# Hybrid transformer step: differential attention, convolution branch, squared-ReLU MLP, final norm

A Trainium2 kernel in Tile, and a series of changes to it. Each change is traced through the code, then its result is given.

The kernel transposes and normalises 1056 token rows, runs the `w_in` products with attention and convolution work interleaved, adds the `w_out` products to the residual, and ends with a squared-ReLU MLP and a final norm. In the `w_in`, `w_out` and MLP products the matrix engine multiplies each operand as a high and a low float32r part; the scalar, vector and GpSimd engines make those parts, the first two empty PSUM, and DMA moves weights and scratch. In the MLP, `b_sums` and `to_x` build sums of activation quarters, and `up_s` and `up_steps` combine seven products per 256-column weight block. Tiles come from tagged pools such as `act[0]`, `act[1]`, `q2`, `wq` and `psF`, and a tile that finds every slot of its tag taken waits until an earlier tile of that tag has had its last access. Recorded data dependencies and these slot waits order the engines.

## The kernel

This version passes the check below. Parts that the changes do not touch are left out, as marked.

~~~python
from collections import deque
from contextlib import ExitStack
import concourse.bass as bass
import concourse.tile as tile
from concourse import mybir
from concourse._compat import with_exitstack
F32 = mybir.dt.float32
F32R = mybir.dt.float32r
AF = mybir.ActivationFunctionType
ALU = mybir.AluOpType
AX = mybir.AxisListType
P = 128
D = 1024
KC = D // P
NT = 1024
NS = 32
TOK = NT + NS
H = 4
HD = 64
VD = 128
WB = 512
DFF = 4096
CW = 31
PAD = CW - 1
EPS = 1e-6
BIG = 1e30
LAM_INIT = 0.2
HT, GW = TOK // 2, TOK // 4
GRP = ((0, 256), (256, 272), (528, 272), (800, 256))
TT = [(P * j, P) for j in range(8)] + [(NT, NS)]
XSET = ((0, 1), (2, 3, 4), (5, 6), (7, 8))
AGRP = ((0, 384), (384, 384), (768, 288))
ORDER, ATT_RATE = "a0b1cd23", 3
LN_RATE, LN_AT, TAIL_RATE = 2, 69, 1
C_ID, C_SC, C_M, C_CUT, C_J, C_OH, C_SS, C_END = 0, 128, 192, 194, 0, 128, 512, 640
@with_exitstack
def hybrid_step(ctx: ExitStack, tc: tile.TileContext, t):
    nc = tc.nc
    PS = bass.MemoryType.PSUM
    cp = ctx.enter_context(tc.tile_pool(name="cp", bufs=1))
    bigp = ctx.enter_context(tc.tile_pool(name="bigp", bufs=8))
    tTp = ctx.enter_context(tc.tile_pool(name="tTp", bufs=2))
    act = [ctx.enter_context(tc.tile_pool(name=f"act{i}", bufs=4)) for i in range(2)]
    pps = ExitStack()
    psS = pps.enter_context(tc.tile_pool(name="psS", bufs=2, space=PS))
    psM = pps.enter_context(tc.tile_pool(name="psM", bufs=2, space=PS))
    psT = pps.enter_context(tc.tile_pool(name="psT", bufs=2, space=PS))
    dram = ctx.enter_context(tc.tile_pool(name="dram", bufs=1, space=bass.MemoryType.DRAM))
# ... lines 49 to 52 left out
    def split(pool, raw, kc, n, eng=None):
        hi = pool.tile([P, kc, n], F32R, tag="whi", name="whi")
        nc.scalar.activation(hi[:], raw, AF.Copy)
        lo = pool.tile([P, kc, n], F32R, tag="wlo", name="wlo")
        (eng or nc.vector).tensor_tensor(lo[:], raw, hi[:].bitcast(F32), ALU.subtract)
        return hi, lo
    def load_block(w, c0, ks=range(KC), eng=None, early=False):
        r = {}
        rp, rt = (tTp, "tT") if early else (rawp, "raw")
        for q in range(0, len(ks), 4):
            kk = ks[q : q + 4]
            n = len(kk)
            raw = rp.tile([P, 4, P], F32, tag=rt, name="raw")
            dma(raw[:, :n], w[P * kk[0] : P * kk[0] + P * n, c0 : c0 + P].rearrange("(c p) n -> p c n", p=P))
            hi, lo = split(wp, raw[:, :n], n, P, eng)
            for c, k in enumerate(kk):
                r[k] = (hi[:, c, :], lo[:, c, :])
        return r
    def products(out, w, ks, cols, xh, xl, k_outer=False):
        seq = [(a, b, k) for a, b in ((0, xh), (0, xl), (1, xh)) for k in ks]
        if k_outer:
            seq.sort(key=lambda e: ks.index(e[2]))
        for i, (a, b, k) in enumerate(seq):
            nc.tensor.matmul(out, w[k][a][:, cols], b[k], start=i == 0, stop=i == len(seq) - 1)
    bg = deque()
    def tick(n):
        for _ in range(n):
            if bg:
                bg.popleft()()
    cst = cp.tile([P, C_CUT], F32, tag="cst", name="cst")
    mhalf = cp.tile([P, 4], F32, tag="mhalf", name="mhalf")
    ones = cp.tile([P, 1], F32, tag="ones", name="ones")
# ... lines 85 to 87 left out
    def act_tiles(nm):
        return [
            [[act[th].tile([P, 4, HT], F32R, tag="q", name=f"{nm}{p}{kh}{th}") for th in range(2)] for kh in range(2)]
            for p in "hl"
        ]
    def act_groups(hi, lo):
        return [
            [[a[k // 4][c0 // HT][:, k % 4, c0 % HT : c0 % HT + n] for k in range(KC)] for a in (hi, lo)]
            for c0, n in GRP
        ]
    def act_cols(a, k, c0, n):
        r = []
        for th in range(2):
            b0, b1 = max(c0, HT * th), min(c0 + n, HT * th + HT)
            if b0 < b1:
                r.append((a[k // 4][th][:, k % 4, b0 - HT * th : b1 - HT * th], b0 - c0, b1 - b0))
        return r
    x2 = [None] * KC
    ph1 = ExitStack()
    accp = ph1.enter_context(tc.tile_pool(name="accp", bufs=1))
    up_ = ph1.enter_context(tc.tile_pool(name="up", bufs=2))
    w4 = ph1.enter_context(tc.tile_pool(name="w4", bufs=5))
    w2 = ph1.enter_context(tc.tile_pool(name="w2", bufs=4))
    vp = ph1.enter_context(tc.tile_pool(name="vp", bufs=2))
    ldp = ph1.enter_context(tc.tile_pool(name="ldp", bufs=2))
    stp = ph1.enter_context(tc.tile_pool(name="stp", bufs=2))
    d0p = ph1.enter_context(tc.tile_pool(name="d0p", bufs=1))
    rawp = ph1.enter_context(tc.tile_pool(name="rawp", bufs=2))
    wp = ph1.enter_context(tc.tile_pool(name="wp", bufs=4))
    sm = ph1.enter_context(tc.tile_pool(name="sm", bufs=4))
    def small_params():
        cs2 = tTp.tile([P, C_END], F32, tag="tT", name="cs2")
        dma(cs2[:], t["cst2"])
        rows = tTp.tile([P, 640], F32, tag="tT", name="rows")
# ... lines 122 to 127 left out
        st = ldp.tile([P, WB], F32, tag="ld", name="st")
        dma(st[0:PAD, :], t["state_conv"][0, 0])
        ps = psT.tile([P, 512], F32, tag="tp", name="pprm")
# ... lines 131 to 134 left out
        pcol = cp.tile([P, 21], F32, tag="pcol", name="pcol")
# ... lines 136 to 138 left out
        wdw = cp.tile([P, 4, 48], F32, tag="wdw", name="wdw")
# ... lines 140 to 144 left out
        st2 = cp.tile([P, 4, 32], F32, tag="st2", name="st2")
# ... lines 146 to 148 left out
        lq = w2.tile([P, 4, HD], F32, tag="w2", name="lq")
        for i, nm in enumerate(("lambda_q1", "lambda_k1", "lambda_q2", "lambda_k2")):
            dma(lq[:, i, :], t[nm].broadcast_to([P, HD]))
        ld = sm.tile([P, 4], F32, tag="ld", name="ld", bufs=1)
# ... lines 153 to 157 left out
        neglam = cp.tile([P, 2], F32, tag="neglam", name="neglam")
# ... lines 159 to 163 left out
        rb = sm.tile([32, H], F32, tag="rb", name="rb", bufs=1)
        dma(rb[:], t["rel_bias"])
        pb = psT.tile([P, 512], F32, tag="tp", name="pbv")
        nc.tensor.matmul(pb[0:H, 0:384], rb[:], cs2[0:32, C_OH : C_OH + 384], start=True, stop=True)
        bv = w2.tile([H, 384], F32, tag="w2", name="bv")
        nc.vector.tensor_copy(bv[:], pb[0:H, 0:384])
        bvd = dram.tile([H, 384], F32, tag="bvd", name="bvd")
        dma(bvd[:], bv[:])
        hk = w4.tile([P, H, 256], F32, tag="w4", name="hk")
        hs = w2.tile([64, 2, 160], F32, tag="w2", name="hs")
# ... lines 174 to 179 left out
        nbd = dram.tile([H, P, 256], F32, tag="nbd", name="nbd")
        for h2 in range(2):
            pn = psT.tile([P, 512], F32, tag="tp", name="pn")
            nc.tensor.matmul(
                pn[:], cs2[:, C_J : C_J + P], hk[:, 2 * h2 : 2 * h2 + 2, :].rearrange("p h k -> p (h k)"),
                start=True, stop=True,
            )
            nb = w2.tile([P, 2, 256], F32, tag="w2", name="nb")
# ... lines 188 to 190 left out
        pn = psT.tile([P, 512], F32, tag="tp", name="pn2")
        nc.tensor.matmul(
            pn[:, 0:320], cs2[0:64, C_SS : C_SS + P], hs[:].rearrange("p h k -> p (h k)"), start=True, stop=True
        )
        sb = w2.tile([P, 2, 160], F32, tag="w2", name="sb")
        nc.vector.tensor_copy(sb[:].rearrange("p h k -> p (h k)"), pn[:, 0:320])
        sbd = dram.tile([P, 2, 160], F32, tag="sbd", name="sbd")
# ... lines 198 to 200 left out
    hx = act_groups(hTh, hTl)
    xts = {}
    def x_load(j):
        c0, n = TT[j]
        xts[j] = w4.tile([P, D], F32, tag="w4", name="xt")
        dma(xts[j][:n], x_p[c0 : c0 + n] if n == P else x_s)
    XT = []
    xTd = dram.tile([P, KC, TOK], F32, tag="xTd", name="xTd")
    rss = {}
    def x_stat(j):
        c0, n = TT[j]
        ss = sm.tile([P, 1], F32, tag="ss", name="ss")
        if j < 2:
            nc.vector.tensor_tensor_reduce(
                ac[:n, j % 4, 0:D], xts[j][:n], xts[j][:n], 1.0, 0.0, ALU.mult, ALU.add, ss[:n]
            )
        else:
            nc.scalar.activation(ac[:n, j % 4, 0:D], xts[j][:n], AF.Square, accum_out=ss[:n])
        rss[j] = sm.tile([P, 1], F32, tag="rs", name="rs")
        nc.vector.tensor_scalar(rss[j][:n], ss[:n], 1.0 / D, EPS, ALU.mult, ALU.add)
        nc.gpsimd.tensor_tensor(rss[j][:n], rss[j][:n], mhalf[:n, 0:1], ALU.pow)
    def x_group(g):
        tiles = XSET[g]
        c0 = TT[tiles[0]][0]
        w = sum(TT[j][1] for j in tiles)
        for k in range(0, KC, 2):
            ps = psS.tile([P, 2, 512], F32, tag="S", name="pst")
            for kk in range(2):
                for j in tiles:
                    t0, n = TT[j]
                    nc.tensor.transpose(
                        ps[:, kk, t0 - c0 : t0 - c0 + n], xts[j][:n, P * (k + kk) : P * (k + kk) + P], ident[:n, :n]
                    )
            for kk in range(2):
                if g == 0:
                    XT.append(bigp.tile([P, TOK], F32, tag="big", name="xT"))
                nc.scalar.activation(XT[k + kk][:, c0 : c0 + w], ps[:, kk, 0:w], AF.Copy)
        pr = psT.tile([P, 512], F32, tag="tp", name="prx")
        for j in tiles:
            t0, n = TT[j]
            nc.tensor.matmul(
                pr[:, t0 - c0 : t0 - c0 + n], rss[j][:n].to_broadcast([n, P]), ident[:n, :n], start=True, stop=True
            )
        for k in range(KC):
            hf = w2.tile([P, 512], F32, tag="w2", name="hfx")[:, 0:w]
            nc.vector.scalar_tensor_tensor(
                hf, XT[k][:, c0 : c0 + w], g1c[:, k : k + 1], pr[:, 0:w], ALU.mult, ALU.mult
            )
            for (hi, o, n), (lo, _, _) in zip(act_cols(hTh, k, c0, w), act_cols(hTl, k, c0, w)):
                nc.scalar.activation(hi, hf[:, o : o + n], AF.Copy)
                nc.vector.tensor_tensor(lo, hf[:, o : o + n], hi.bitcast(F32), ALU.subtract)
            if g == 3:
                dma(xTd[:, k, :], XT[k][:])
# ... lines 254 to 259 left out
    def dense(w, kind, ix, g, k_outer=False):
        c0, n = GRP[g]
        pt = psM.tile([P, 512], F32, tag="mm", name="pm")
        ps = pt[:, 0:n]
        products(ps, w, range(KC), slice(0, P), *hx[g], k_outer=k_outer)
        if kind == "b":
            if g == 0:
                u2s[ix] = up_.tile([P, 1116], F32, tag="u2", name="u2")
# ... lines 268 to 280 left out
        elif kind == "q":
            if g == 0:
                kq["q", ix] = kq_tiles()
                qbs[ix] = vp.tile([P, 2, NS], F32, tag="qb", name="qb", bufs=3)
# ... lines 285 to 295 left out
        else:
            if g == 0:
                tT[kind, ix] = tTp.tile([P, TOK], F32, tag="tT", name="tT")
            nc.scalar.activation(tT[kind, ix][:, c0 : c0 + n], ps, AF.Copy)
    def natural(src, ps, half):
        for s in range(4):
            c0 = 512 * half + P * s
            nc.tensor.transpose(ps[:, P * s : P * s + P], src[:, c0 : c0 + P], ident)
    def kq_tiles():
        return [bigp.tile([P, TOK], F32R, tag="big", name=nm) for nm in ("kqh", "kql")]
    def kq_split(src):
        hi, lo = kq_tiles()
        nc.scalar.activation(hi[:, 0:NT], src[:, 0:NT], AF.Copy)
        nc.vector.tensor_tensor(lo[:, 0:NT], src[:, 0:NT], hi[:, 0:NT].bitcast(F32), ALU.subtract)
        return hi, lo
    late = deque()
    def k_out(ix, kT, half):
        ps = psM.tile([P, 512], F32, tag="mm", name="pk")
        st = stp.tile([P, 4, P], F32, tag="st", name="stk")
        if half < 2:
            natural(kT, ps, half)
            nc.scalar.activation(st[:].rearrange("p j d -> p (j d)"), ps[:], AF.Copy)
            dma(t["o_k_prompt"][0, 0, 512 * half : 512 * half + 512, ix, :].rearrange("(j p) d -> p j d", p=P), st[:])
        else:
            nc.tensor.transpose(ps[0:NS, 0:P], kT[:, NT:TOK], ident)
            nc.scalar.activation(st[0:NS, 0, :], ps[0:NS, 0:P], AF.Copy)
            dma(t["o_k_sample"][0, 0, :, ix, :], st[0:NS, 0, :])
    def dense_end(kind, ix):
        if kind == "a":
# ... lines 325 to 327 left out
            ps = psM.tile([P, 512], F32, tag="mm", name="pco")
            nc.tensor.transpose(ps[0:PAD, 0:P], u2[:, 1024:1054], ident)
            nc.tensor.transpose(ps[0:PAD, P : 2 * P], u2[:, 1086:1116], ident)
            co = stp.tile([32, 256], F32, tag="st", name="co")
# ... lines 332 to 343 left out
        elif kind == "k":
            kT = tT.pop(("k", ix))
            kq["k", ix] = kq_split(kT)
            kns[ix] = vp.tile([P, NS], F32, tag="kns", name="kns", bufs=3)
            nc.vector.tensor_copy(kns[ix][:], kT[:, NT:TOK])
            late.extend([lambda half=half: k_out(ix, kT, half) for half in range(3)])
        elif kind == "v":
            vT = tT.pop(("v", ix))
            nbs[ix] = vp.tile([P, 256], F32, tag="nb", name="nb")
            dma(nbs[ix][:], nbd[ix])
            Vh[ix] = vp.tile([P, 8, P], F32, tag="V", name="V")
            for half in range(2):
                ps = psM.tile([P, 512], F32, tag="mm", name="pv")
                natural(vT, ps, half)
                nc.scalar.activation(Vh[ix][:, 4 * half : 4 * half + 4, :], ps[:].rearrange("p (j d) -> p j d", j=4), AF.Copy)
            ps = psM.tile([P, 512], F32, tag="mm", name="pv2")
            nc.tensor.transpose(ps[0:NS, 0:P], vT[:, NT:TOK], ident)
            vn[ix] = vp.tile([NS, P], F32, tag="vn", name="vn")
# ... lines 362 to 364 left out
    NY, NE = 543, 558
    d0s = {}
    def conv_step(cb, j):
# ... lines 368 to 374 left out
        elif j == 16:
            d0s[cb] = d0p.tile([P, NE], F32, tag="d0", name="d0")
# ... lines 377 to 390 left out
    def ln_tile(j):
        c0, n = TT[j]
        a0 = c0 if n == P else 1054
        ps = psM.tile([P, 4, P], F32, tag="mm", name="pln")
        for cb in (3, 2, 1, 0):
            nc.tensor.transpose(ps[:n, cb, :], acc[cb][:, a0 : a0 + n], ident)
        yn[j] = ac[:, :, c0 : c0 + P] if n == P else up_.tile([P, 4, P], F32, tag="u2", name="yn")
        y = yn[j]
        nc.scalar.activation(y[:n], ps[:n], AF.Copy)
        st = sm.tile([P, 6], F32, tag="st6", name="st6")
        nc.vector.bn_stats(st[:n], y[:n])
        mv = sm.tile([P, 2], F32, tag="mv", name="mv")
        nc.vector.bn_aggr(mv[:n], st[:n])
        rs = sm.tile([P, 2], F32, tag="rsl", name="rsl")
# ... lines 405 to 408 left out
    def ln_back(g, cb):
        c0, w = AGRP[g]
        ps = psM.tile([P, 512], F32, tag="mm", name="plb")
        for j in range(3 * g, 3 * g + 3):
            t0, n = TT[j]
            nc.tensor.transpose(ps[:, t0 - c0 : t0 - c0 + n], yn[j][:n, cb, :], ident[:n, :n])
        th = stp.tile([P, 384], F32, tag="st", name="thc")
        gs, bs = pcol[:, 4 + cb : 5 + cb], pcol[:, 8 + cb : 9 + cb]
        nc.scalar.activation(th[:, :w], ps[:, :w], AF.Tanh, scale=gs, bias=bs)
        z2 = acc[cb][:, c0 : c0 + w]
        nc.scalar.activation(z2, ps[:, :w], AF.Identity, scale=gs, bias=bs)
        nc.vector.scalar_tensor_tensor(z2, th[:, :w], 1.0, z2, ALU.add, ALU.mult)
    def to_cat(kc, c0, n, src):
        for (hi, o, m), (lo, _, _) in zip(act_cols(cath, kc, c0, n), act_cols(catl, kc, c0, n)):
            nc.scalar.activation(hi, src[:, o : o + m], AF.Copy)
            nc.vector.tensor_tensor(lo, src[:, o : o + m], hi.bitcast(F32), ALU.subtract)
    spilled = {}
    pend = []
    ascr = dram.tile([P, 2, H, TOK], F32, tag="ascr", name="ascr")
    def att_scores(h, i, s0):
# ... lines 429 to 432 left out
        mn = sm.tile([P, 4], F32, tag="mn", name="mn")
        s1 = sm.tile([P, 2], F32, tag="s1", name="s1")
        if i < 4:
            st = psS.tile([P, 2, 512], F32, tag="S", name="ps")
            sc = [st[:, m, 0:nk] for m in range(2)]
        else:
            sc = [psS.tile([P, 1024], F32, tag="S", name="ps")[:, 0:nk] for m in range(2)]
# ... lines 440 to 451 left out
        for m in range(2):
# ... lines 453 to 458 left out
            if i >= 4 or m == 0:
                pt = w4.tile([P, 1024], F32, tag="w4", name="p")
# ... lines 461 to 470 left out
    def att_values(h, i, a, o, ss):
        nb_ = i + 1
        aT = w4.tile([P, 1024], F32, tag="w4", name="aT") if i >= 4 else w2.tile([P, 512], F32, tag="w2", name="aT")
        for j0 in range(0, nb_, 4):
            j1 = min(nb_, j0 + 4)
            ps = psT.tile([P, 512], F32, tag="tp", name="pat")
# ... lines 477 to 479 left out
        po = psT.tile([P, P], F32, tag="tp", name="po")
# ... lines 481 to 484 left out
    def sub_norm(h, g, o, ss, n, nb_, s0, gc):
        rs = sm.tile([P, 3], F32, tag="rsq" if s0 is not None else "rss", name="rsq", bufs=2)
        if s0 is None:
            nc.vector.tensor_scalar(rs[:n, :nb_], ss[:n, :nb_], 1.0 / VD, EPS, ALU.mult, ALU.add)
        else:
            nc.vector.scalar_tensor_tensor(rs[:, :nb_], s0[:, :nb_], EPS, s0[:, :nb_], ALU.mult, ALU.mult)
            nc.vector.scalar_tensor_tensor(rs[:, :nb_], ss[:, :nb_], 1.0 / VD, rs[:, :nb_], ALU.mult, ALU.add)
        nc.gpsimd.tensor_tensor(rs[:n, :nb_], rs[:n, :nb_], mhalf[:n, :nb_], ALU.pow)
        nc.vector.tensor_tensor(
            o[:n, :nb_, :], o[:n, :nb_, :], rs[:n, :nb_].unsqueeze(2).to_broadcast([n, nb_, P]), ALU.mult
        )
        return lambda: sub_norm_out(h, g, o, n, nb_, s0, gc)
    def sub_norm_out(h, g, o, n, nb_, s0, gc):
        ps = psT.tile([P, 512], F32, tag="tp", name="pot")
# ... lines 499 to 504 left out
        for hc, sl, c, m in parts:
            c0, src = AGRP[g][0] + c, ps[:, sl]
            if cath is None:
                his = [(w2.tile([P, 384], F32R, tag="w2", name="ahi")[:, 0:m], 0, m)]
                los = [(w2.tile([P, 384], F32R, tag="w2", name="alo")[:, 0:m], 0, m)]
# ... lines 510 to 543 left out
    def sample_scores(pr, half, hh):
        ck = t["cache_k"][0, 0]
        if half == 0 and hh == 0:
            ssc[pr] = w4.tile([P, TOK], F32, tag="w4", name="psm")
        h = 2 * pr + hh
        kn = ldp.tile([P, 4, P], F32, tag="ld", name="kn")
        dma(kn[:], ck[512 * half : 512 * half + 512, h, :].rearrange("(j p) d -> p j d", p=P))
        pk = psT.tile([P, 512], F32, tag="tp", name="pkc")
        for s in range(4):
            nc.tensor.transpose(pk[:, P * s : P * s + P], kn[:, s, :], ident)
        kc = w2.tile([P, 512], F32, tag="w2", name="kc")
        nc.scalar.activation(kc[:], pk[:], AF.Copy)
        r = slice(64 * hh, 64 * hh + 64)
        ps = psT.tile([P, 512], F32, tag="tp", name="pss")
# ... lines 558 to 560 left out
    def sample_softmax(pr):
        p = ssc.pop(pr)
        pn = psT.tile([P, 512], F32, tag="tp", name="psn")
# ... lines 564 to 567 left out
        sb = ldp.tile([P, 160], F32, tag="ld", name="sb")
        dma(sb[:], sbd[:, pr, :])
        mn = sm.tile([P, 1], F32, tag="mns", name="mns", bufs=1)
# ... lines 571 to 573 left out
        s = sm.tile([P, 4], F32, tag="ssm", name="ssm", bufs=1)
        nc.scalar.activation(p[:], p[:], AF.Exp, bias=mn[:, 0:1], scale=-1.0, accum_out=s[:, 0:1])
        nc.vector.reciprocal(s[:, 3:4], s[:, 0:1])
        misc = w2.tile([P, 384], F32, tag="w2", name="misc")
# ... lines 578 to 580 left out
    def sample_combine(pr):
        p, misc, cf = sat[pr]
        pt = psT.tile([P, 512], F32, tag="tp", name="pst2")
        for j in range(8):
            nc.tensor.matmul(pt[:, 64 * j : 64 * j + 64], p[:, P * j : P * j + P], cf, start=True, stop=True)
        aT = w2.tile([P, 512], F32, tag="w2", name="aTs")
        nc.scalar.activation(aT[:], pt[:], AF.Copy)
        sat[pr] = aT, misc
        pt2 = psT.tile([P, 512], F32, tag="tp", name="pst3")
        nc.tensor.matmul(pt2[0:NS, 0:64], p[:, 1024:TOK], cf, start=True, stop=True)
        nc.scalar.activation(misc[0:NS, 64:128], pt2[0:NS, 0:64], AF.Copy)
    sss = {}
    def sample_values(pr, hh):
# ... lines 594 to 597 left out
        if hh == 0:
            sss[pr] = sm.tile([P, 3], F32, tag="sss", name="sss", bufs=1)
        ss = sss[pr]
        h = 2 * pr + hh
        po = psT.tile([P, P], F32, tag="tp", name="pso")
        for half in range(2):
            vc = ldp.tile([P, 4, P], F32, tag="ld", name="vc")
# ... lines 605 to 618 left out
    def resid(ob):
        if ob in (4, 5):
            x2[ob] = tTp.tile([P, TOK], F32, tag="tT", name="x2")
        else:
            x2[ob] = bigp.tile([P, TOK], F32, tag="big", name="x2")
        dma(x2[ob][:], xTd[:, ob, :])
# ... lines 625 to 627 left out
    def scores(h, i):
        g = i // 3
        if i % 3 == 0:
            s0s[h, g] = sm.tile([P, 3], F32, tag="s0", name="s0")
        cur[h, i] = att_scores(h, i, s0s[h, g][:, i % 3 : i % 3 + 1])
    def unit(h, i):
# ... lines 634 to 638 left out
        if i % 3 == 0:
            os_[h, g] = (
                w2.tile([P, 3, P], F32, tag="w2", name="o"), sm.tile([P, 3], F32, tag="ssq", name="ssq")
            )
        o, ss = os_[h, g]
        att_values(h, i, cur.pop((h, i)), o[:, i % 3, :], ss[:, i % 3 : i % 3 + 1])
        flush()
        if i in (2, 5, 7):
            pend.append(sub_norm(h, g, o, ss, P, i % 3 + 1, s0s[h, g], 0))
    def flush():
        while pend:
            pend.pop(0)()
    def att_tick(n):
        for _ in range(n):
            if att:
                att.popleft()()
            if smp:
                smp.popleft()()
    A0, B0 = 1536, 2048
    kqv = lambda h: [(512 + P * h, "k", h), (P * h, "q", h), (1024 + P * h, "v", h)]
    glu = lambda c: [(B0 + P * c, "b", c), (A0 + P * c, "a", c)]
    blocks = []
    for c in ORDER:
        blocks += kqv(int(c)) if c.isdigit() else glu("abcd".index(c))
    cath = catl = None
    ac = accp.tile([P, 4, 1088], F32, tag="acc", name="ac")
    acc = [ac[:, cb, :] for cb in range(4)]
    x_load(0)
    dma(cst[:], t["cst"])
    g1r = stp.tile([KC, P], F32, tag="st", name="g1r")
    dma(g1r[:], t["ln1_g"].rearrange("o (r p) -> (o r) p", p=P))
    x_load(1)
    ws = [load_block(w_in, blocks[0][0], eng=nc.gpsimd)]
    pg = psT.tile([P, 512], F32, tag="tp", name="pg")
    nc.tensor.transpose(pg[:, 0:KC], g1r[:], ident[0:KC, 0:KC])
    g1c = cp.tile([P, KC], F32, tag="g1c", name="g1c")
    nc.vector.tensor_copy(g1c[:], pg[:, 0:KC])
    for j in XSET[0]:
        x_stat(j)
    x_group(0)
    ws.append(load_block(w_in, blocks[1][0], eng=nc.gpsimd, early=True))
    for g in range(4):
        if g < 3:
            for j in XSET[g + 1]:
                x_load(j)
                x_stat(j)
            x_group(g + 1)
        if g == 3:
            pcol, wdw, st2, neglam, nbd, sbd = small_params()
        for n in range(2):
            dense(ws[n], blocks[n][1], blocks[n][2], g, k_outer=True)
    for n in range(2):
        dense_end(blocks[n][1], blocks[n][2])
    nw = load_block(w_in, blocks[2][0], eng=nc.gpsimd)
    quota = 0.0
    for n in range(2, len(blocks)):
        _, kind, ix = blocks[n]
        w = nw
        if n + 1 < len(blocks):
            nw = load_block(w_in, blocks[n + 1][0], eng=nc.gpsimd)
        quota = min(quota + ATT_RATE, len(att) + 0.99)
        att_tick(int(quota))
        quota -= int(quota)
        for g in range(4):
            dense(w, kind, ix, g)
            if late:
                late.popleft()()
            if 4 * n + g >= LN_AT:
                tick(LN_RATE)
# ... lines 708 to 725 left out
    def out_part(ob, w, ks, gs=range(4), k_outer=True):
        for g in gs:
            c0, n = GRP[g]
            pt = psM.tile([P, 512], F32, tag="mm", name="pm")
            products(pt[:, 0:n], w, ks, slice(0, P), *cx[g], k_outer=k_outer)
            xs = x2[ob][:, c0 : c0 + n]
            nc.vector.tensor_tensor(xs, pt[:, 0:n], xs, ALU.add)
    while len(att) > 7:
        att_tick(1)
        tick(TAIL_RATE)
    flush()
    from_scratch()
    PARTS = [0, 1], [4, 5, 6, 7], [2, 3]
    def part(i, ob):
        out_part(ob, load_block(w_out, P * ob, PARTS[i], eng=nc.gpsimd), PARTS[i])
    for o2 in range(0, 6, 2):
        w = {}
        for ob in (o2, o2 + 1):
            resid(ob)
            w[ob] = load_block(w_out, P * ob, PARTS[0], eng=nc.gpsimd)
        for gs in ((0, 1), (2, 3)):
            for ob in (o2, o2 + 1):
                out_part(ob, w[ob], PARTS[0], gs)
    tick(len(bg))
    while att or smp:
        att_tick(1)
    flush()
# ... lines 753 to 759 left out
    sm2 = ctx.enter_context(tc.tile_pool(name="sm2", bufs=2, side="right"))
    ph2 = ExitStack()
    wq = ctx.enter_context(tc.tile_pool(name="wq", bufs=14, reuse_waits="tile"))
    q2 = ctx.enter_context(tc.tile_pool(name="q2", bufs=8, reuse_waits="tile"))
    sqp = ph2.enter_context(tc.tile_pool(name="sqp", bufs=2, reuse_waits="tile"))
    ssacc = bigp.tile([P, TOK], F32, tag="big", name="ssacc")
    def quad(pool, nm, dt=F32):
        return pool.tile([P, 4, HT], dt, tag="q", name=nm)
    def split_to(raw, hi, lo):
        nc.scalar.activation(hi, raw, AF.Copy)
        nc.vector.tensor_tensor(lo, raw, hi.bitcast(F32), ALU.subtract)
        return hi, lo
    def w_tile(nm, dt=F32R):
        return wq.tile([P, 4, P], dt, tag="w", name=nm)
    def w_raw(w, r0, c0, n=4):
        raw = w_tile("wraw", F32)[:, 0:n, :]
        dma(raw, w[r0 : r0 + P * n, c0 : c0 + P].rearrange("(c p) n -> p c n", p=P))
        return raw
    def w_split(raw):
        if raw.shape[1] == 2:
            both = w_tile("wboth")
            return split_to(raw, both[:, 0:2, :], both[:, 2:4, :])
        return split_to(raw, w_tile("whi")[:], w_tile("wlo")[:])
    B = [[quad(q2, f"B{kh}{th}") for th in range(2)] for kh in range(2)]
    Bs = [[quad(q2, f"B{kh}0{p}", F32R) for p in "hl"] for kh in range(2)]
    def rows_in(ob, c0, n):
        xs = x2[ob][:, c0 : c0 + n]
        if ob == 0:
            nc.scalar.activation(ssacc[:, c0 : c0 + n], xs, AF.Square)
        else:
            sq = sqp.tile([P, 272], F32, tag="sq", name="sq2")[:, 0:n]
            nc.scalar.activation(sq, xs, AF.Square)
            nc.gpsimd.tensor_tensor(ssacc[:, c0 : c0 + n], ssacc[:, c0 : c0 + n], sq, ALU.add)
        kh, k, th, s = ob // 4, ob % 4, c0 // HT, slice(c0 % HT, c0 % HT + n)
        nc.scalar.activation(B[kh][th][:, k, s], xs, AF.Copy, scale=pcol[:, 12 + ob : 13 + ob])
        if th == 0:
            split_to(B[kh][0][:, k, s], Bs[kh][0][:, k, s], Bs[kh][1][:, k, s])
    T = {}
    def b_sums(g):
        s = slice(GW * g, GW * g + GW)
        sub = lambda o, a, b: nc.vector.tensor_tensor(o[:, :, s], a, b, ALU.subtract)
        if g == 0:
            for i in (1, 2, 4):
                T[i] = quad(act[0], f"T{i}")
        sub(T[1], B[0][1][:, :, s], B[0][0][:, :, s])
        sub(T[2], B[1][1][:, :, s], T[1][:, :, s])
        sub(B[0][1], B[1][1][:, :, s], B[0][1][:, :, s])
        sub(T[4], B[1][0][:, :, s], T[2][:, :, s])
# ... lines 808 to 817 left out
    x2d = dram.tile([P, KC, TOK], F32, tag="x2d", name="x2d")
    def spill(th):
        for ob in (0, 1, 2, 3, 6, 7, 4, 5):
            dma(x2d[:, ob, HT * th : HT * th + HT], x2[ob][:, HT * th : HT * th + HT])
    ups_a = {}
    def up_a(p):
        ups_a[p] = [w_split(w_raw(w_up, 512 * kh, 256 * p)) for kh in range(2)]
    for c0, n in GRP:
        for ob in range(3):
            rows_in(ob, c0, n)
    for g in range(4):
        for ob in range(3, KC):
            ps = psM.tile([P, 512], F32, tag="mm", name="pw")
            c0, w = GRP[g]
            v = ps[:, 0:w]
            products(v, wo[ob], PARTS[2] if ob < 6 else [4, 5, 6, 7, 0, 1, 2, 3], slice(0, P), *cx[g])
            xs = x2[ob][:, c0 : c0 + w]
            nc.vector.tensor_tensor(xs, v, xs, ALU.add)
            rows_in(ob, c0, w)
        if g == 1:
            spill(0)
        if g == 2:
            up_a(0)
            b_sums(0)
    pps.close()
    psF = ctx.enter_context(tc.tile_pool(name="psF", bufs=4, space=PS, reuse_waits="tile"))
    NP_, NPRE = DFF // 256, 5
    ud = dram.tile([7, NP_, P, HT], F32, tag="ud", name="ud")
    def acc_tile():
        return psF.tile([P, 2, 512], F32, tag="f", name="pf")
    def mm1(out, w, b, c0, n, first):
        seq = [(w[i], b[j], k) for i, j in ((0, 0), (0, 1), (1, 0)) for k in range(4)]
        for i, (wi, bj, k) in enumerate(seq):
            nc.tensor.matmul(
                out, wi[:, k, :], bj[:, k, c0 : c0 + n],
                start=first and i == 0, stop=i == len(seq) - 1, skip_group_check=not first,
            )
    def mm(ps, w, b, first):
        for hb in range(2):
            mm1(ps[:, hb, 0:GW], w, b, GW * hb, GW, first)
        return ps[:, :, 0:GW]
    def halves(x):
        return x.rearrange("p (b n) -> p b n", b=2)
    def relu2(dst, src):
        nc.scalar.activation(dst, src, AF.Relu)
        nc.scalar.activation(dst, dst, AF.Square)
    praw = {}
    def up_load(p, pool):
        praw[p] = pool.tile([P, 4, HT], F32, tag="q", name="praw").rearrange("p k n -> p (k n)")[:, 0:2048].rearrange(
            "p (k n) -> p k n", k=8
        )
        dma(praw[p], w_up[:, 256 * p : 256 * p + 256].rearrange("(k p) n -> p k n", p=P))
    def up_parts(p):
        raw = praw.pop(p)
        a11, a12, a21, a22 = [raw[:, 4 * kh : 4 * kh + 4, P * m : P * m + P] for m in range(2) for kh in range(2)]
        s1, s3 = a21, []
        tt = nc.vector.tensor_tensor
        def part(i):
            if i == 6:
                s3.append(w_tile("s3", F32)[:])
                tt(s3[0], a11, a21, ALU.subtract)
                tt(s1, a21, a22, ALU.add)
                tt(a11, s1, a11, ALU.subtract)
            if i == 3:
                tt(a12, a12, a11, ALU.subtract)
            return {1: a11, 6: a11, 2: a12, 7: s3 and s3[0], 5: s1, 4: a22, 3: a12}[i]
        return part
    def up_s(p, first):
        part = up_parts(p)
        r = {i: w_split(part(i)) for i in ((1, 6, 2, 7, 5, 3, 4) if first else (6, 7, 5, 3, 4))}
        if first:
            ups_a[p] = [r[1], r[2]]
        return [r[i] for i in (6, 7, 5, 3, 4)]
    BX = {n: tuple(x[:] for x in Bs[n - 1]) for n in (1, 2)}
    slot0 = {}
    def store(p, j, t, n=2):
        dma(ud[j : j + n, p].rearrange("j p n -> p j n"), t[:, 0:n, :])
    def up_p1(p):
        ps = acc_tile()
        v = mm(ps, ups_a[p][0], BX[1], True)
        t = slot0[p] = bigp.tile([P, 2, HT], F32, tag="big", name="o0")
        nc.scalar.activation(halves(t[:, 1, :]), v, AF.Copy)
        return ps
    def up_p2(p, ps, u11=None):
        u11 = halves(slot0[p][:, 0, :] if u11 is None else u11)
        nc.scalar.activation(u11, mm(ps, ups_a.pop(p)[1], BX[2], False), AF.Relu)
        nc.scalar.activation(u11, u11, AF.Square)
    def up_steps(p, ws, ps1):
        t0 = slot0.pop(p)
        u11, p1 = t0[:, 0, :], t0[:, 1, :]
        t1 = bigp.tile([P, 2, HT], F32, tag="big", name="o1")
        c12, c22 = t1[:, 0, :], t1[:, 1, :]
        t2 = bigp.tile([P, 2, HT], F32, tag="big", name="o2")
        c21 = t2[:, 0, :]
        add = lambda o, ps, b: nc.vector.tensor_tensor(halves(o), ps, halves(b), ALU.add)
        sub = lambda o, a, b: nc.vector.tensor_tensor(o, a, b, ALU.subtract)
        add(c12, mm(acc_tile(), ws[0], BX[6], True), p1)
        yield
        if ps1 is not None:
            up_p2(p, ps1, u11)
            yield
        pc = acc_tile()
        add(c22, mm(pc, ws[1], BX[7], True), c12)
        yield
        pd = acc_tile()
        add(c22, mm(pd, ws[2], BX[5], True), c22)
        relu2(c22, c22)
        yield
        pre = t2[:, 1, :]
        add(pre, mm(pd, ws[3], BX[3], False), c12)
        relu2(pre, pre)
        t3 = o3q[:, 2 * (p % 2), :] if p >= NP_ - 2 else tTp.tile([P, HT], F32, tag="tT", name="o3")[:]
        sub(p1, pre, u11)
        sub(t3, c22, p1)
        store(p, 0, t0)
        dma(ud[6, p], t3)
        yield
        add(c21, mm(pc, ws[4], BX[4], False), c12)
        sub(c12, c22, pre)
        store(p, 2, t1)
        relu2(c21, c21)
        sub(pre, c21, t3)
        store(p, 4, t2)
    rsd = dram.tile([1, TOK], F32, tag="rsd", name="rsd")
    def row_stat():
        v = bigp.tile([P, 2, HT], F32, tag="big", name="vrow")
        for th in range(2):
            ps = acc_tile()
            for hb in range(2):
                c0 = HT * th + GW * hb
                nc.tensor.matmul(ps[0:1, hb, 0:GW], ones[:], ssacc[:, c0 : c0 + GW], start=True, stop=True)
            nc.vector.tensor_scalar(halves(v[0:1, th, :]), ps[0:1, :, 0:GW], 1.0 / D, EPS, ALU.mult, ALU.add)
        dma(rsd[:], v[0:1].rearrange("p b n -> p (b n)"))
    def to_x(n):
        raw, ph, pl = {
            6: (T[2], act[1], act[1]), 7: (B[0][1], act[1], act[1]), 5: (T[1], act[0], q2), 4: (T[4], q2, act[0]),
            3: (B[1][1], act[0], q2),
        }[n]
        BX[n] = split_to(raw[:], quad(ph, f"X{n}h", F32R)[:], quad(pl, f"X{n}l", F32R)[:])
    pend1 = None
    for p in range(NPRE):
        ps = up_p1(p)
        if pend1:
            up_p2(*pend1)
        pend1 = p, ps
        if p == 0:
            b_sums(1)
            spill(1)
            to_x(6)
            to_x(7)
        if p + 1 < NPRE:
            up_a(p + 1)
        if p == 1:
            to_x(5)
        if p == 2:
            to_x(4)
            to_x(3)
    up_load(0, q2)
    up_load(1, act[0])
    nxt = up_s(0, False)
    up_p2(*pend1)
    row_stat()
    for p in range(NP_ - 2):
        ws = nxt
        ps1 = up_p1(p) if p >= NPRE else None
        up_load(p + 2, (q2, act[0])[p % 2])
        if p + 1 < NP_ - 2:
# ... lines 985 to 987 left out
    UVAR = {1: 0, 2: 4, 6: 6, 7: 2, 4: 5, 5: 1, 3: 3}
    ops_u, raw_u = {}, {}
    def u_load(c, i, pool=act[0]):
        raw_u[c, i] = quad(pool, "du")[:]
        dma(raw_u[c, i], ud[UVAR[i], 4 * c : 4 * c + 4].rearrange("k p n -> p k n"))
    def u_split(c, i):
        ops_u[c, i] = split_to(raw_u.pop((c, i)), quad(q2, "dh", F32R)[:], quad(q2, "dl", F32R)[:])
    last = [NP_ - 2, NP_ - 1]
    o3q = quad(q2, "o3q")
    u_load(0, 1, q2)
    u_split(0, 1)
    u_load(0, 2, q2)
    by = {}
    raws = [up_parts(p) for p in last]
# ... lines 1002 to 1006 left out
    steps = [up_steps(p, [by[p, i] for i in (6, 7, 5, 3, 4)], ps1) for p, ps1 in [(p, up_p1(p)) for p in last]]
    while steps:
        steps = [s for s in steps if next(s, steps) is not steps]
    ph2.close()
    phd = ExitStack()
    lnp = phd.enter_context(tc.tile_pool(name="lnp", bufs=1, reuse_waits="tile"))
    wd = w_down.rearrange("(a s p) n -> s p a n", s=2, p=P)
    NCH = NP_ // 4
    xa = [bigp.tile([P, 2, HT], F32, tag="big", name="xa") for _ in range(KC)]
    a2t = [tTp.tile([P, 2, HT], F32, tag="tT", name="a2") for _ in range(2)]
    a2 = [a2t[m // 2][:, m % 2, :] for m in range(4)]
    ACC = {2: a2}
    for nm, kh, th in ((1, 0, 0), (5, 0, 1), (3, 1, 0), (4, 1, 1)):
        ACC[nm] = [xa[4 * kh + m][:, th, :] for m in range(4)]
    FT = [(P * j, P) for j in range(4)] + [(4 * P, HT - 4 * P)]
    FT += [(HT, 91), (HT + 91, 91), (HT + 182, 90), (HT + 272, P), (HT + 400, P)]
    rs2 = sm2.tile([P, len(FT)], F32, tag="rs2", name="rs2", bufs=1)
    vb = lnp.tile([P, TOK], F32, tag="vb", name="vb")
    def row_scales():
        dma(vb[:], rsd[:].broadcast_to([P, TOK]))
        nc.gpsimd.memset(rs2[:], 1.0)
        for j, (c0, n) in enumerate(FT):
            dma(rs2[0:n, j : j + 1], rsd[:, c0 : c0 + n].rearrange("o n -> n o"))
        nc.vector.reciprocal(rs2[:], rs2[:])
    xq = {}
    def residual_load(kh, th):
        xq[kh, th] = quad(act[0], "xq")
        dma(xq[kh, th][:], x2d[:, 4 * kh : 4 * kh + 4, HT * th : HT * th + HT])
    def residual(kh, th):
        x = xq.pop((kh, th))
        v = vb[:, HT * th : HT * th + HT].unsqueeze(1).to_broadcast([P, 4, HT])
        nc.vector.tensor_tensor(x[:], x[:], v, ALU.mult)
        for m in range(4):
            a = xa[4 * kh + m][:, th, :]
            nc.vector.tensor_tensor(a, a, x[:, m, :], ALU.add)
    raws, sums = {}, {}
    def d_a(c, i):
        s, dh = ((0, 0), (1, 0), (0, 1), (1, 1))[i]
        raws[c, i] = quad(act[1], "da")[:, :, 0:512]
        dma(raws[c, i], wd[s][:, 4 * c : 4 * c + 4, 512 * dh : 512 * dh + 512])
    PRODS = (1, 2, 6, 7, 4, 5, 3)
    def w_of(c, i):
        if i in (1, 2):
            return raws[c, i - 1]
        if i == 6:
            a11, a12, a21, a22 = [raws[c, j] for j in range(4)]
            s1 = sums[c, 5] = quad(act[0], "ds1")[:, :, 0:512]
            nc.vector.tensor_tensor(s1, a21, a22, ALU.add)
            nc.vector.tensor_tensor(a11, s1, a11, ALU.subtract)
            nc.vector.tensor_tensor(a21, a22, a11, ALU.subtract)
            nc.vector.tensor_tensor(a12, a12, a11, ALU.subtract)
            sums[c, 6], sums[c, 7], sums[c, 3], sums[c, 4] = a11, a21, a12, a22
        return sums[c, i]
    def w_prep(c, i):
        raw = w_of(c, i)
        return [w_split(raw[:, :, P * m : P * m + P]) for m in range(4)]
    def add(o, ps):
        nc.vector.tensor_tensor(o, ps, o, ALU.add)
    fin = deque()
    def fin_step():
        if fin:
            fin.popleft()()
# ... lines 1069 to 1071 left out
    LAST = ((0, 272, (5, 6, 7)), (272, 256, (8, 9)))
# ... lines 1073 to 1107 left out
    def final(j):
        c0, n = FT[j]
        th = c0 // HT
        ps = psF.tile([P, KC, P], F32, tag="f", name="pfin")
        for k in (4, 5, 6, 7, 0, 1, 2, 3):
            nc.tensor.transpose(ps[:n, k, :], xa[k][:, th, c0 - HT * th : c0 - HT * th + n], ident)
        y = quad(act[j % 2], "y").rearrange("p k n -> p (k n)")[:n, 0:D]
        f = ps[:n].rearrange("p k d -> p (k d)")
        ss = sm2.tile([P, 1], F32, tag="ssf", name="ssf", bufs=5)[:n]
        r = rs2[:n, j : j + 1]
        nc.scalar.activation(y, f, AF.Square, scale=r, accum_out=ss)
        nc.vector.tensor_scalar(ss, ss, 1.0 / D, EPS, ALU.mult, ALU.add)
        nc.gpsimd.tensor_tensor(ss, ss, mhalf[:n, 0:1], ALU.pow)
        nc.vector.tensor_tensor(ss, ss, r, ALU.mult)
        nc.vector.scalar_tensor_tensor(y, f, ss, lnfb[:n], ALU.mult, ALU.mult)
        m = max(0, min(n, NT - c0))
        if m:
# ... lines 1125 to 1127 left out
    seq = [(c, i) for c in range(NCH) for i in PRODS]
    loads = deque()
    for c in range(NCH):
        loads.extend([
# ... lines 1132 to 1134 left out
    def load_step():
        if loads:
            for k, c, i in loads.popleft():
                (d_a if k == "a" else u_load)(c, i)
    RES = {(1, 2): (0, 0), (1, 4): (1, 0), (2, 2): (0, 1), (2, 4): (1, 1)}
# ... lines 1140 to 1142 left out
    for n, (c, i) in enumerate(seq):
        w = nw
        load_step()
        if n + 1 < len(seq):
            u_split(*seq[n + 1])
            nw = w_prep(*seq[n + 1])
        if (c, i) == (0, 3):
            row_scales()
        if (c, i) in RES:
            residual_load(*RES[c, i])
        if (c, i) == (NCH - 1, 4):
            lnfb = quad(act[1], "lnfb").rearrange("p k n -> p (k n)")[:, 0:D]
            dma(lnfb, t["ln_f_g"].unsqueeze(0).broadcast_to([P, D]))
        d_run(c, i, w)
        if (c, i) in RES:
            residual(*RES[c, i])
    while fin:
        fin_step()
    phd.close()
_INS = ["x_prompt", "x_sample", "cache_k", "cache_v", "state_conv", "rel_bias", "ln1_g", "w_in",
        "lambda_q1", "lambda_k1", "lambda_q2", "lambda_k2", "subln_g", "w_dw", "b_dw", "conv_ln_g",
        "conv_ln_b", "w_out", "ln2_g", "w_up", "w_down", "ln_f_g"]
_OUTS = [
# ... lines 1166 to 1169 left out
def _bucket(rel):
    n = abs(rel)
    if n < 8:
        b = n
    else:
        b = 8 + sum(n >= s for s in (12, 16, 23, 32, 46, 64, 91))
    return b + (16 if rel > 0 else 0)
# ... lines 1177 to 1193 left out
def kernel(**inputs):
# ... lines 1195 to 1201 left out
    for name in _INS:
        a = _np.ascontiguousarray(inputs[name])
        arrays[f"in_{name}"] = a
        t[name] = nc.dram_tensor(f"in_{name}", a.shape, _mybir.dt.from_np(a.dtype), kind="ExternalInput").ap()
    for name, a in _constants().items():
        arrays[f"in_{name}"] = a
        t[name] = nc.dram_tensor(f"in_{name}", a.shape, F32, kind="ExternalInput").ap()
    for name, shape in _OUTS:
        t[name] = nc.dram_tensor(name, shape, F32, kind="ExternalOutput").ap()
# ... lines 1211 to 1215 left out
~~~

## The check

Each version is built for the chip and then run in the instruction-level simulator with its race detector on. The run must end, and the outputs must be finite and agree with the reference within bounds. A version can fail by a data race (a PSUM bank conflict among them), a semaphore race, a deadlock, NaN or inf, wrong values, a read of memory that it has not written, or a refusal by the build. The simulator fills memory that was never written with NaN and refuses most reads of bytes that still belong to an earlier tile. Tile gives a tile its slot at its first write; tiles of one tag take their slots in the order in which the code first writes them, while other ready work may be reordered; a deadlock over slots is found when the kernel is built.

## Change 1, to the kernel above

~~~diff
--- before.py
+++ after.py
@@ -795,16 +795,19 @@
         if th == 0:
             split_to(B[kh][0][:, k, s], Bs[kh][0][:, k, s], Bs[kh][1][:, k, s])
     T = {}
-    def b_sums(g):
-        s = slice(GW * g, GW * g + GW)
-        sub = lambda o, a, b: nc.vector.tensor_tensor(o[:, :, s], a, b, ALU.subtract)
-        if g == 0:
+    def b_sums(g, which, k0, n):
+        if not T:
             for i in (1, 2, 4):
                 T[i] = quad(act[0], f"T{i}")
-        sub(T[1], B[0][1][:, :, s], B[0][0][:, :, s])
-        sub(T[2], B[1][1][:, :, s], T[1][:, :, s])
-        sub(B[0][1], B[1][1][:, :, s], B[0][1][:, :, s])
-        sub(T[4], B[1][0][:, :, s], T[2][:, :, s])
+        s = slice(GRP[g][0] - HT, GRP[g][0] - HT + GRP[g][1])
+        k = slice(k0, k0 + n)
+        sub = lambda o, a, b: nc.vector.tensor_tensor(o[:, k, s], a[:, k, s], b[:, k, s], ALU.subtract)
+        if 1 in which:
+            sub(T[1], B[0][1], B[0][0])
+        if 2 in which:
+            sub(T[2], B[1][1], T[1])
+            sub(B[0][1], B[1][1], B[0][1])
+            sub(T[4], B[1][0], T[2])
     wo = {}
     for ob in range(3, KC):
         if ob < 6:
@@ -825,6 +828,7 @@
     for c0, n in GRP:
         for ob in range(3):
             rows_in(ob, c0, n)
+    SUMS = {3: [((1,), 0, 4)], 5: [((2,), 0, 2)], 6: [((2,), 2, 1)], 7: [((2,), 3, 1)]}
     for g in range(4):
         for ob in range(3, KC):
             ps = psM.tile([P, 512], F32, tag="mm", name="pw")
@@ -834,11 +838,13 @@
             xs = x2[ob][:, c0 : c0 + w]
             nc.vector.tensor_tensor(xs, v, xs, ALU.add)
             rows_in(ob, c0, w)
+            if g > 1 and ob in SUMS:
+                for a in SUMS[ob]:
+                    b_sums(g, *a)
         if g == 1:
             spill(0)
         if g == 2:
             up_a(0)
-            b_sums(0)
     pps.close()
     psF = ctx.enter_context(tc.tile_pool(name="psF", bufs=4, space=PS, reuse_waits="tile"))
     NP_, NPRE = DFF // 256, 5
@@ -950,8 +956,8 @@
         dma(rsd[:], v[0:1].rearrange("p b n -> p (b n)"))
     def to_x(n):
         raw, ph, pl = {
-            6: (T[2], act[1], act[1]), 7: (B[0][1], act[1], act[1]), 5: (T[1], act[0], q2), 4: (T[4], q2, act[0]),
-            3: (B[1][1], act[0], q2),
+            6: (T[2], act[1], act[1]), 7: (B[0][1], act[1], act[1]), 5: (T[1], act[0], q2), 4: (T[4], q2, q2),
+            3: (B[1][1], q2, q2),
         }[n]
         BX[n] = split_to(raw[:], quad(ph, f"X{n}h", F32R)[:], quad(pl, f"X{n}l", F32R)[:])
     pend1 = None
@@ -961,7 +967,6 @@
             up_p2(*pend1)
         pend1 = p, ps
         if p == 0:
-            b_sums(1)
             spill(1)
             to_x(6)
             to_x(7)
@@ -969,18 +974,18 @@
             up_a(p + 1)
         if p == 1:
             to_x(5)
-        if p == 2:
-            to_x(4)
-            to_x(3)
-    up_load(0, q2)
-    up_load(1, act[0])
+            for pp, pool in ((0, q2), (2, q2), (1, act[0])):
+                up_load(pp, pool)
     nxt = up_s(0, False)
     up_p2(*pend1)
+    to_x(3)
+    to_x(4)
     row_stat()
     for p in range(NP_ - 2):
         ws = nxt
         ps1 = up_p1(p) if p >= NPRE else None
-        up_load(p + 2, (q2, act[0])[p % 2])
+        if p:
+            up_load(p + 2, (q2, act[0])[p % 2])
         if p + 1 < NP_ - 2:
             nxt = up_s(p + 1, p + 1 >= NPRE)
         for _ in up_steps(p, ws, ps1):
~~~

The change computes `b_sums` in smaller pieces during the `w_out` loop, puts both halves of `to_x(3)` and `to_x(4)` in `q2`, runs them after `up_s(0, False)`, and issues three `up_load` calls at `p == 1`. Two things are to be checked: whether each `b_sums` slice reads only columns of `B` that `rows_in` has written, and whether `q2`'s eight slots cover every tile live there at once.

With `HT` 528, `b_sums` takes columns 0:272 at `g` 2 and 272:528 at `g` 3, the ones `rows_in` writes there for `th` 1. The call at `ob` 3 reads rows 0:4 of `B[0]`; those at 5, 6 and 7 read rows 0:2, 2 and 3 of `B[1]`, already written. Groups 0 and 1 filled the `th` 0 tiles. This place holds.

After `to_x(5)`, `q2` holds four `Bs` tiles, `X5l` and `B11`; `praw[0]` and `praw[2]` make eight. `up_s(0, False)` frees `praw[0]` for `X3h`. `X3l` then waits: its own subtraction still reads `B11`, and later trips read the `Bs` tiles and `X5l`.

Only `praw[2]` could leave, once `p` 2 is split into `wq`. `up_steps` for `p` 0 stops at `BX[3]`, holding `pc`, `pd` and the four `wq` tiles of parts 3 and 4. `o2` of `p` 0 is first written there, and `o1` of `p` 1 comes after it in `bigp`, so product 6 of `p` 1 cannot leave `psF`. With the `pc` of `p` 1 all four `psF` slots are taken; product 5 of `p` 1 cannot start, and parts 5, 3 and 4 of `p` 1 keep six more `wq` slots. Four of fourteen are left, one too few for `s3` and parts 6 and 7 of `p` 2. `praw[2]` stays, so `X3l` waits on itself.

Verdict: it deadlocks.

Result: the version deadlocked.

~~~text
DeadlockException: Deadlock detected!
Tile da_10425 (needed by I-10426, InstDMACopy from kernel.py::1051) is waiting for a slot of tag 'q' of pool 'act1' (bufs=4); all of that tag's slots are held by X6h_6663, X6l_6664, X7h_6667, X7l_6668.
Tile X3l_6993 (needed by I-6995, InstTensorTensor from kernel.py::770) is waiting for a slot of tag 'q' of pool 'q2' (bufs=8); all of that tag's slots are held by B00h_6077, B00l_6078, B10h_6079, B10l_6080, B11_6076, X3h_6992, X5l_6749, praw_6754.
Tile praw_7903 (needed by I-7904, InstDMACopy from kernel.py::875) is waiting for a slot of tag 'q' of pool 'act0' (bufs=4); all of that tag's slots are held by T4_6407, X5h_6748, praw_7180, praw_7524.
[cut]
~~~

## Change 2, to the kernel above

~~~diff
--- before.py
+++ after.py
@@ -795,16 +795,19 @@
         if th == 0:
             split_to(B[kh][0][:, k, s], Bs[kh][0][:, k, s], Bs[kh][1][:, k, s])
     T = {}
-    def b_sums(g):
-        s = slice(GW * g, GW * g + GW)
-        sub = lambda o, a, b: nc.vector.tensor_tensor(o[:, :, s], a, b, ALU.subtract)
-        if g == 0:
+    def b_sums(g, which, k0, n):
+        if not T:
             for i in (1, 2, 4):
                 T[i] = quad(act[0], f"T{i}")
-        sub(T[1], B[0][1][:, :, s], B[0][0][:, :, s])
-        sub(T[2], B[1][1][:, :, s], T[1][:, :, s])
-        sub(B[0][1], B[1][1][:, :, s], B[0][1][:, :, s])
-        sub(T[4], B[1][0][:, :, s], T[2][:, :, s])
+        s = slice(GRP[g][0] - HT, GRP[g][0] - HT + GRP[g][1])
+        k = slice(k0, k0 + n)
+        sub = lambda o, a, b: nc.vector.tensor_tensor(o[:, k, s], a[:, k, s], b[:, k, s], ALU.subtract)
+        if 1 in which:
+            sub(T[1], B[0][1], B[0][0])
+        if 2 in which:
+            sub(T[2], B[1][1], T[1])
+            sub(B[0][1], B[1][1], B[0][1])
+            sub(T[4], B[1][0], T[2])
     wo = {}
     for ob in range(3, KC):
         if ob < 6:
@@ -825,6 +828,7 @@
     for c0, n in GRP:
         for ob in range(3):
             rows_in(ob, c0, n)
+    SUMS = {3: [((1,), 0, 4)], 5: [((2,), 0, 2)], 6: [((2,), 2, 1)], 7: [((2,), 3, 1)]}
     for g in range(4):
         for ob in range(3, KC):
             ps = psM.tile([P, 512], F32, tag="mm", name="pw")
@@ -834,11 +838,13 @@
             xs = x2[ob][:, c0 : c0 + w]
             nc.vector.tensor_tensor(xs, v, xs, ALU.add)
             rows_in(ob, c0, w)
+            if g > 1 and ob in SUMS:
+                for a in SUMS[ob]:
+                    b_sums(g, *a)
         if g == 1:
             spill(0)
         if g == 2:
             up_a(0)
-            b_sums(0)
     pps.close()
     psF = ctx.enter_context(tc.tile_pool(name="psF", bufs=4, space=PS, reuse_waits="tile"))
     NP_, NPRE = DFF // 256, 5
@@ -950,8 +956,8 @@
         dma(rsd[:], v[0:1].rearrange("p b n -> p (b n)"))
     def to_x(n):
         raw, ph, pl = {
-            6: (T[2], act[1], act[1]), 7: (B[0][1], act[1], act[1]), 5: (T[1], act[0], q2), 4: (T[4], q2, act[0]),
-            3: (B[1][1], act[0], q2),
+            6: (T[2], act[1], act[1]), 7: (B[0][1], act[1], act[1]), 5: (T[1], act[0], q2), 4: (T[4], q2, q2),
+            3: (B[1][1], q2, q2),
         }[n]
         BX[n] = split_to(raw[:], quad(ph, f"X{n}h", F32R)[:], quad(pl, f"X{n}l", F32R)[:])
     pend1 = None
@@ -961,7 +967,6 @@
             up_p2(*pend1)
         pend1 = p, ps
         if p == 0:
-            b_sums(1)
             spill(1)
             to_x(6)
             to_x(7)
@@ -969,18 +974,18 @@
             up_a(p + 1)
         if p == 1:
             to_x(5)
-        if p == 2:
-            to_x(4)
-            to_x(3)
-    up_load(0, q2)
-    up_load(1, act[0])
+            for pp, pool in ((0, q2), (2, q2), (1, act[0])):
+                up_load(pp, pool)
+    to_x(3)
+    to_x(4)
     nxt = up_s(0, False)
     up_p2(*pend1)
     row_stat()
     for p in range(NP_ - 2):
         ws = nxt
         ps1 = up_p1(p) if p >= NPRE else None
-        up_load(p + 2, (q2, act[0])[p % 2])
+        if p:
+            up_load(p + 2, (q2, act[0])[p % 2])
         if p + 1 < NP_ - 2:
             nxt = up_s(p + 1, p + 1 >= NPRE)
         for _ in up_steps(p, ws, ps1):
~~~

The change spreads `b_sums` over the last two column groups, issues the first three `up_load` calls at `p == 1`, and runs `to_x(3)` and `to_x(4)`, now wholly in `q2`, before `up_s(0, False)`. Two things are to be checked: whether `q2` can give each `to_x` half a slot without waiting on later work, and whether every `praw[p]` is loaded exactly once before `up_parts(p)` pops it.

After `to_x(5)`, `q2` holds four `Bs` tiles, `X5l` and `B11`, and the loads of `praw[0]` and `praw[2]` make eight. `X3h` needs a slot from the later `up_s(0, False)`, which reads no `BX` and can run ahead, so `praw[0]` leaves. `X3l` needs one more. Its own subtraction still reads `B11`, later trips read `X5l` and the `Bs` tiles, and `praw[2]` leaves only when `p` 2 is split.

That split needs `wq`. `up_steps` for `p` 0 stops at `BX[3]`, holding `pc`, `pd` and the four `wq` tiles of parts 3 and 4. `o2` of `p` 0 is first written there, and `o1` of `p` 1 comes after it in `bigp`, so product 6 of `p` 1 cannot leave `psF`. With the `pc` of `p` 1 all four `psF` slots are taken; product 5 of `p` 1 cannot start, and parts 5, 3 and 4 of `p` 1 keep six more `wq` slots. Four of fourteen are left, one too few for `s3` and parts 6 and 7 of `p` 2. The split of `p` 2 stops there, which closes the circle at `X3l`.

The loads are 0, 2 and 1 at `p == 1`, then 3 to 15 from trips 1 to 13, each once and before its pop. That place holds, but the slots cannot.

Verdict: it deadlocks.

Result: the version deadlocked.

~~~text
DeadlockException: Deadlock detected!
Tile da_10425 (needed by I-10426, InstDMACopy from kernel.py::1051) is waiting for a slot of tag 'q' of pool 'act1' (bufs=4); all of that tag's slots are held by X6h_6663, X6l_6664, X7h_6667, X7l_6668.
Tile X3l_6942 (needed by I-6944, InstTensorTensor from kernel.py::770) is waiting for a slot of tag 'q' of pool 'q2' (bufs=8); all of that tag's slots are held by B00h_6077, B00l_6078, B10h_6079, B10l_6080, B11_6076, X3h_6941, X5l_6749, praw_6754.
Tile praw_7903 (needed by I-7904, InstDMACopy from kernel.py::875) is waiting for a slot of tag 'q' of pool 'act0' (bufs=4); all of that tag's slots are held by T4_6407, X5h_6748, praw_7180, praw_7524.
[cut]
~~~

## Change 3, to the kernel above

~~~diff
--- before.py
+++ after.py
@@ -210,12 +210,7 @@
     def x_stat(j):
         c0, n = TT[j]
         ss = sm.tile([P, 1], F32, tag="ss", name="ss")
-        if j < 2:
-            nc.vector.tensor_tensor_reduce(
-                ac[:n, j % 4, 0:D], xts[j][:n], xts[j][:n], 1.0, 0.0, ALU.mult, ALU.add, ss[:n]
-            )
-        else:
-            nc.scalar.activation(ac[:n, j % 4, 0:D], xts[j][:n], AF.Square, accum_out=ss[:n])
+        nc.scalar.activation(ac[:n, j % 4, 0:D], xts[j][:n], AF.Square, accum_out=ss[:n])
         rss[j] = sm.tile([P, 1], F32, tag="rs", name="rs")
         nc.vector.tensor_scalar(rss[j][:n], ss[:n], 1.0 / D, EPS, ALU.mult, ALU.add)
         nc.gpsimd.tensor_tensor(rss[j][:n], rss[j][:n], mhalf[:n, 0:1], ALU.pow)
@@ -668,12 +663,13 @@
     g1r = stp.tile([KC, P], F32, tag="st", name="g1r")
     dma(g1r[:], t["ln1_g"].rearrange("o (r p) -> (o r) p", p=P))
     x_load(1)
+    x_load(2)
     ws = [load_block(w_in, blocks[0][0], eng=nc.gpsimd)]
     pg = psT.tile([P, 512], F32, tag="tp", name="pg")
     nc.tensor.transpose(pg[:, 0:KC], g1r[:], ident[0:KC, 0:KC])
     g1c = cp.tile([P, KC], F32, tag="g1c", name="g1c")
     nc.vector.tensor_copy(g1c[:], pg[:, 0:KC])
-    for j in XSET[0]:
+    for j in range(3):
         x_stat(j)
     x_group(0)
     ws.append(load_block(w_in, blocks[1][0], eng=nc.gpsimd, early=True))
~~~

The change computes every `x_stat` sum of squares with the scalar engine's `Square` activation, and adds `x_load(2)` and `x_stat(2)` ahead of `x_group(0)` while the later loop over `XSET[1]` stays as it was. Two things are to be checked: whether `w4`'s five slots serve the `xt` tiles in first-write order, and whether `x_group(1)` reads an `rss[2]` and `xts[2]` that are live and complete.

`w4` has five slots, and its first writes run `xt` 0, 1, 2, then 2 again, 3 and 4 from the loop over `XSET[1]`. The early tile 2 is read only by the `Square` of the early `x_stat(2)`; tiles 0 and 1 end with the transposes of `x_group(0)`. None of these readers needs a later `xt`, so the sixth tile gets a slot. `x_group(1)` keeps three tiles, leaving two for 5 and 6. No wait points forward.

The second `x_load(2)` binds `xts[2]` to a fresh tile with the same rows, 256 to 383, and the second `x_stat(2)` rebinds `rss[2]`. `x_group(1)` comes after both, so its reads depend on that DMA and that `pow`. Tag `rs` has four slots: 0, 1 and both tiles for 2. The early one ends at its `pow`, and 0 and 1 end in `x_group(0)`, which makes room for 3 and 4. The Trainium skill's page "ScalarE activation tables: per-element evaluation and per-set limits" says the accumulator output adds the fp32 results along the free dimension, and the kernel before the change already uses this form for `j` from 2 up, so `ss` remains the sum of squares.

Verdict: it passes the check.

Result: the version passed the check.

## Change 4, to the kernel above

~~~diff
--- before.py
+++ after.py
@@ -795,16 +795,19 @@
         if th == 0:
             split_to(B[kh][0][:, k, s], Bs[kh][0][:, k, s], Bs[kh][1][:, k, s])
     T = {}
-    def b_sums(g):
-        s = slice(GW * g, GW * g + GW)
-        sub = lambda o, a, b: nc.vector.tensor_tensor(o[:, :, s], a, b, ALU.subtract)
-        if g == 0:
+    def b_sums(g, which, k0, n):
+        if not T:
             for i in (1, 2, 4):
                 T[i] = quad(act[0], f"T{i}")
-        sub(T[1], B[0][1][:, :, s], B[0][0][:, :, s])
-        sub(T[2], B[1][1][:, :, s], T[1][:, :, s])
-        sub(B[0][1], B[1][1][:, :, s], B[0][1][:, :, s])
-        sub(T[4], B[1][0][:, :, s], T[2][:, :, s])
+        s = slice(GRP[g][0] - HT, GRP[g][0] - HT + GRP[g][1])
+        k = slice(k0, k0 + n)
+        sub = lambda o, a, b: nc.vector.tensor_tensor(o[:, k, s], a[:, k, s], b[:, k, s], ALU.subtract)
+        if 1 in which:
+            sub(T[1], B[0][1], B[0][0])
+        if 2 in which:
+            sub(T[2], B[1][1], T[1])
+            sub(B[0][1], B[1][1], B[0][1])
+            sub(T[4], B[1][0], T[2])
     wo = {}
     for ob in range(3, KC):
         if ob < 6:
@@ -825,6 +828,7 @@
     for c0, n in GRP:
         for ob in range(3):
             rows_in(ob, c0, n)
+    SUMS = {3: [((1,), 0, 4)], 5: [((2,), 0, 2)], 6: [((2,), 2, 1)], 7: [((2,), 3, 1)]}
     for g in range(4):
         for ob in range(3, KC):
             ps = psM.tile([P, 512], F32, tag="mm", name="pw")
@@ -834,11 +838,13 @@
             xs = x2[ob][:, c0 : c0 + w]
             nc.vector.tensor_tensor(xs, v, xs, ALU.add)
             rows_in(ob, c0, w)
+            if g > 1 and ob in SUMS:
+                for a in SUMS[ob]:
+                    b_sums(g, *a)
         if g == 1:
             spill(0)
         if g == 2:
             up_a(0)
-            b_sums(0)
     pps.close()
     psF = ctx.enter_context(tc.tile_pool(name="psF", bufs=4, space=PS, reuse_waits="tile"))
     NP_, NPRE = DFF // 256, 5
@@ -950,8 +956,8 @@
         dma(rsd[:], v[0:1].rearrange("p b n -> p (b n)"))
     def to_x(n):
         raw, ph, pl = {
-            6: (T[2], act[1], act[1]), 7: (B[0][1], act[1], act[1]), 5: (T[1], act[0], q2), 4: (T[4], q2, act[0]),
-            3: (B[1][1], act[0], q2),
+            6: (T[2], act[1], act[1]), 7: (B[0][1], act[1], act[1]), 5: (T[1], act[0], q2), 4: (T[4], q2, q2),
+            3: (B[1][1], q2, q2),
         }[n]
         BX[n] = split_to(raw[:], quad(ph, f"X{n}h", F32R)[:], quad(pl, f"X{n}l", F32R)[:])
     pend1 = None
@@ -961,7 +967,6 @@
             up_p2(*pend1)
         pend1 = p, ps
         if p == 0:
-            b_sums(1)
             spill(1)
             to_x(6)
             to_x(7)
@@ -969,18 +974,18 @@
             up_a(p + 1)
         if p == 1:
             to_x(5)
-        if p == 2:
-            to_x(4)
-            to_x(3)
-    up_load(0, q2)
-    up_load(1, act[0])
+            for pp, pool in ((0, q2), (2, q2), (1, act[0])):
+                up_load(pp, pool)
+    to_x(3)
+    to_x(4)
     nxt = up_s(0, False)
     up_p2(*pend1)
     row_stat()
     for p in range(NP_ - 2):
         ws = nxt
         ps1 = up_p1(p) if p >= NPRE else None
-        up_load(p + 2, (q2, act[0])[p % 2])
+        if p:
+            up_load(p + 2, (q2, act[0])[p % 2])
         if p + 1 < NP_ - 2:
             nxt = up_s(p + 1, p + 1 >= NPRE)
         for _ in up_steps(p, ws, ps1):
@@ -1022,6 +1027,26 @@
     FT += [(HT, 91), (HT + 91, 91), (HT + 182, 90), (HT + 272, P), (HT + 400, P)]
     rs2 = sm2.tile([P, len(FT)], F32, tag="rs2", name="rs2", bufs=1)
     vb = lnp.tile([P, TOK], F32, tag="vb", name="vb")
+    rsd = dram.tile([1, TOK], F32, tag="rsd", name="rsd")
+    def squares(kh, th):
+        x = xq.pop((kh, th))
+        v = vb[:, HT * th : HT * th + HT]
+        nc.scalar.activation(x[:], x[:], AF.Square)
+        nc.vector.tensor_tensor(x[:, 0:2, :], x[:, 0:2, :], x[:, 2:4, :], ALU.add)
+        if kh:
+            nc.vector.tensor_tensor(v, v, x[:, 0, :], ALU.add)
+            nc.vector.tensor_tensor(v, v, x[:, 1, :], ALU.add)
+        else:
+            nc.vector.tensor_tensor(v, x[:, 0, :], x[:, 1, :], ALU.add)
+    def row_stat():
+        for th in range(2):
+            ps = acc_tile()
+            for hb in range(2):
+                c0 = HT * th + GW * hb
+                nc.tensor.matmul(ps[0:1, hb, 0:GW], ones[:], vb[:, c0 : c0 + GW], start=True, stop=True)
+            v = vb[0:1, HT * th : HT * th + HT]
+            nc.vector.tensor_scalar(halves(v), ps[0:1, :, 0:GW], 1.0 / D, EPS, ALU.mult, ALU.add)
+        dma(rsd[:], vb[0:1, :])
     def row_scales():
         dma(vb[:], rsd[:].broadcast_to([P, TOK]))
         nc.gpsimd.memset(rs2[:], 1.0)
@@ -1136,7 +1161,9 @@
         if loads:
             for k, c, i in loads.popleft():
                 (d_a if k == "a" else u_load)(c, i)
-    RES = {(1, 2): (0, 0), (1, 4): (1, 0), (2, 2): (0, 1), (2, 4): (1, 1)}
+    SQR = {(0, 6): (0, 0), (0, 4): (1, 0), (0, 3): (0, 1), (1, 2): (1, 1)}
+    STAT = 1, 6
+    RES = {(1, 5): (0, 0), (2, 2): (1, 0), (2, 4): (0, 1), (2, 3): (1, 1)}
     load_step()
     load_step()
     nw = w_prep(*seq[0])
~~~

The change splits `b_sums`, moves `to_x(3)` and `to_x(4)` wholly into `q2`, issues `up_load` earlier, defines `squares` with a second `rsd` and `row_stat`, adds `SQR` and `STAT`, and reschedules `RES`. Two things are to be checked: whether the `rsd` tile that `row_scales` reads is one that a `row_stat` call has written, and whether `q2`'s eight slots hold all tiles live after `to_x(5)`.

The printed call `row_stat()` stands before the second definition, so the old body fills the first `rsd`. The name is then bound to a second tile, which `row_scales` reads at `(c, i) == (0, 3)`. The new body would sum `vb` after `squares`, but the diff introduces `squares`, `SQR` and `STAT` and uses none. That is a read of unwritten memory; it appears only in simulation, while slots are settled at build.

After `to_x(5)`, `q2` holds four `Bs` tiles, `X5l`, `B11`, `praw[0]` and `praw[2]`: eight. `up_s(0, False)` can run ahead and free `praw[0]` for `X3h`. `X3l` then finds `B11` held by its own subtraction and `X5l` and the `Bs` tiles needed by later trips.

`praw[2]` leaves only when `p` 2 is split into `wq`. `up_steps` for `p` 0 stops at `BX[3]`, holding `pc`, `pd` and the four `wq` tiles of parts 3 and 4. `o2` of `p` 0 is first written there, and `o1` of `p` 1 comes after it in `bigp`, so product 6 of `p` 1 cannot leave `psF`. With the `pc` of `p` 1 all four `psF` slots are taken; product 5 of `p` 1 cannot start, and parts 5, 3 and 4 of `p` 1 keep six more `wq` slots. Four of fourteen are left, one too few for `s3` and parts 6 and 7 of `p` 2, and `X3l` waits on itself.

Verdict: it deadlocks.

Result: the version deadlocked.

~~~text
DeadlockException: Deadlock detected!
Tile da_10426 (needed by I-10427, InstDMACopy from kernel.py::1071) is waiting for a slot of tag 'q' of pool 'act1' (bufs=4); all of that tag's slots are held by X6h_6663, X6l_6664, X7h_6667, X7l_6668.
Tile X3l_6942 (needed by I-6944, InstTensorTensor from kernel.py::770) is waiting for a slot of tag 'q' of pool 'q2' (bufs=8); all of that tag's slots are held by B00h_6077, B00l_6078, B10h_6079, B10l_6080, B11_6076, X3h_6941, X5l_6749, praw_6754.
Tile praw_7903 (needed by I-7904, InstDMACopy from kernel.py::875) is waiting for a slot of tag 'q' of pool 'act0' (bufs=4); all of that tag's slots are held by T4_6407, X5h_6748, praw_7180, praw_7524.
[cut]
~~~
